# A change to a kernel

A Trainium2 kernel in raw Bass. Each change is traced through the code before it is run; then its result is given, and at the end why.

## The inputs

From the reference program:

~~~python
D_MODEL = 1024
BATCH = 1
SEQ = 1024
DEPTH = 1
DEC_BATCH = 8
DEC_SEQ = 4
PAST_LEN = 256
PAGE_SIZE = 128
H_A = 4
DK_A = 128
DV_A = 128
CONV_A = 4
DELTA_CHUNK = 64
QKV_A = 2 * H_A * DK_A + H_A * DV_A
H_B = 4
DH_B = 64
DV_B = 2 * DH_B
Q_BLOCK = 128
NUM_BUCKETS = 32
MAX_DISTANCE = 128
NEG_INF = -1e30
BRANCH_W = H_A * DV_A
D_FF = 2816
CONV_F = 3
EPS = 1e-6
SPLIT_SIZES = (QKV_A, H_A * DV_A, H_A, H_A, H_B * 2 * DH_B, H_B * 2 * DH_B, H_B * DV_B, D_MODEL, D_MODEL)
N_IN = QKV_A + H_A * DV_A + 2 * H_A + 2 * H_B * 2 * DH_B + H_B * DV_B + 2 * D_MODEL
kernel_name = 'hybrid_gdn_diffattn_convffn_step'
~~~

The reference program's inputs, by name, type and shape:

~~~text
x_prompt: float32 [1, 1024, 1024]
x_sample: float32 [8, 4, 1024]
cache_k: float32 [1, 20, 128, 4, 128]
cache_v: float32 [1, 20, 128, 4, 128]
state_delta: float32 [1, 8, 4, 128, 128]
state_conv_a: float32 [1, 8, 3, 1536]
state_conv_ffn: float32 [1, 8, 2, 5632]
page_table: int32 [8, 2]
rel_bias: float32 [32, 4]
norm_mix: float32 [1, 1024]
w_in: float32 [1, 1024, 5640]
conv_a: float32 [1, 4, 1536]
a_log: float32 [1, 4]
dt_bias: float32 [1, 4]
onorm_a: float32 [1, 128]
qnorm_b: float32 [1, 64]
knorm_b: float32 [1, 64]
lam_q1: float32 [1, 64]
lam_k1: float32 [1, 64]
lam_q2: float32 [1, 64]
lam_k2: float32 [1, 64]
subln_b: float32 [1, 128]
w_branch: float32 [1, 2, 512, 1024]
w_o: float32 [1, 1024, 1024]
norm_ffn: float32 [1, 1024]
w_up: float32 [1, 1024, 5632]
conv_f: float32 [1, 3, 5632]
conv_f_b: float32 [1, 5632]
w_down: float32 [1, 2816, 1024]
~~~

## The kernel

This version passes the check below. Parts that the changes do not touch are left out, as marked.

~~~python
import math
from contextlib import ExitStack
import numpy as np
import concourse.bass as bass
from concourse import mybir
F32 = mybir.dt.float32
F32R = mybir.dt.float32r
I32 = mybir.dt.int32
ALU = mybir.AluOpType
ACT = mybir.ActivationFunctionType
AX = mybir.AxisListType
P = 128
D = 1024
KC = D // P
SEQ = 1024
NSEQ, QN = 8, 4
NS = NSEQ * QN
T = SEQ + NS
TPAD = SEQ + 128
PT = SEQ // P
NB, BW = 3, T // 3
H = 4
DH = 128
W = H * DH
QKV = 3 * W
CA = QKV // P
# ... lines 27 to 36 left out
C_BA = QKV + W
C_Q = C_BA + 2 * H
C_K, C_V = C_Q + W, C_Q + 2 * W
C_GA = C_Q + 3 * W
C_GB = C_GA + D
LEVELS = 7
# ... lines 43 to 85 left out
class Links:
    def __init__(self, eng, sem, base=0):
        self.eng, self.sem, self.base, self.n = eng, sem, base, 0
# ... lines 89 to 107 left out
    for _ in range(3):
# ... lines 109 to 115 left out
M_END = 212800
ROW = T * 4
M_CONST = 0
M_SMALL = 11776
M_H = 12800
M_QKV = M_H + 2 * KC * TPAD * 4
M_Z = M_QKV + 2 * H * ROW + (PT + 1) * W * 4
M_OA = M_Z + H * ROW
M_OB = M_OA + 2 * H * ROW
M_BIAS = M_END - 5536
M_MIX = M_H
M_U = M_MIX + 2 * KC * ROW
# ... lines 128 to 130 left out
class Core:
    def __init__(self, nc, dram):
        self.nc, self.d, self.sems = nc, dram, []
    def put(self, name, shape, offset, dt=F32):
        return self.nc.alloc_sbuf_tensor_at(name, shape, dt, offset=SBUF + offset)
    def area(self, pre, offset, end):
        at = [offset]
        def sb(name, shape, dt=F32):
            t = self.put(f"{pre}_{name}", shape, at[0], dt)
            at[0] += -(-int(np.prod(shape[1:])) * 4 // 32) * 32
            assert at[0] <= end, (pre, name, at[0], end)
            return t
        return sb
    def ps(self, ctx, name, banks=1):
        shape = [P, 512] if banks == 1 else [P, banks, 512]
        return ctx.enter_context(self.nc.psum_tensor(name, shape, F32))
    def sem(self, name):
        self.sems.append(self.nc.alloc_semaphore(name=name))
        return self.sems[-1]
    def clear(self):
        self.nc.clear_and_free_semaphores(self.sems)
        self.sems = []
        self.nc.all_engine_barrier()
    def c(self, name, n=P):
        a, b = CONST_AT[name]
# ... lines 156 to 162 stand in the diff
            sem(n) for n in ("const_in", "small_in", "bias_rows_out", "bias_in"))
        table_ready, rows_done, rows_sb, steps, lam_e, b16_done, b16_sb = (
# ... lines 165 to 174 left out
        scratch = nc.dram_tensor("bias_rows", (H, P, ML), F32, kind="Internal").ap()
        block = ctx.enter_context(nc.Block())
# ... lines 177 to 182 stand in the diff
            for n, name in enumerate(("lam_q1", "lam_k1", "lam_q2", "lam_k2")):
                act.dma_start(lams[:, n, :], d[name].partition_broadcast(P).rearrange("p a n -> p (a n)")).then_inc(small_in, 16)
            for buf, name in ((k.qw, "qnorm_b"), (k.kw, "knorm_b"), (k.alog, "a_log"), (k.dtb, "dt_bias")):
                act.dma_start(buf[:, :], d[name].partition_broadcast(P).rearrange("p a n -> p (a n)")).then_inc(small_in, 16)
            with nc.allow_non_contiguous_dma(reason="a few columns"):
                act.dma_start(k.wmix[:, :], d["norm_mix"].rearrange("a (c p) -> p (a c)", p=P)).then_inc(small_in, 16)
# ... lines 189 to 192 left out
            act.wait_ge(steps, 4)
# ... lines 194 to 212 left out
        def _(dve):
            link = Links(dve, steps)
            link(dve.memset(rel[BUCKETS:BUCKETS + 1, :], NEG))
            dve.wait_ge(small_in, 16 * 13)
            link(dve.tensor_tensor(prod[:, :, :], lams[:, 0:4:2, :], lams[:, 1:4:2, :], ALU.mult))
            link(dve.tensor_reduce(dots[:, :], prod[:, :, :], AX.X, ALU.add))
            link(dve.tensor_copy(relb[:, :, :], over(rel[:, :], P)))
            dve.wait_ge(lam_e, 1)
            link(dve.scalar_tensor_tensor(k.lam[:, :], dots[:, 1:2], -1.0, dots[:, 0:1], ALU.mult, ALU.add))
            link(dve.tensor_scalar(k.lam[:, :], k.lam[:, :], LAM0, None, ALU.add))
            link(dve.tensor_scalar(k.subln[:, :], k.subln[:, :], 1.0 - LAM0, None, ALU.mult))
        @block.tensor
        def _(pe):
            pe.wait_ge(const_in, 16)
            pe.wait_ge(steps, 4)
            for h in range(H):
                pe.matmul(prow[h][:, 0:ML], relb[:, h, :], k.c("hot", BUCKETS + 1), start=True, stop=True).then_inc(rows_done, 1)
            pe.wait_ge(bias_in, 16 * 2 * H)
            pe.matmul(p16[:, 0:PAST + QN], k.c("spread", 4 * QN), b16[:, :], start=True, stop=True).then_inc(b16_done, 1)
# ... lines 232 to 236 left out
    if n > 1:
        body(n - 1, False, True)
# ... lines 239 to 251 stand in the diff
        sp.dma_start(self.raw[u][:, 0:src.shape[1], :], src).then_inc(self.raw_in[u], 16)
    def high(self, act, u, i, kc, first):
        act.wait_ge(self.raw_in[u], 16 * i + 16)
        if not first:
            act.wait_ge(self.used[u], i)
        act.activation(self.hi[u][:, 0:kc, :], self.raw[u][:, 0:kc, :], ACT.Copy).then_inc(self.hi_ready[u], 1)
    def low(self, dve, u, i, kc):
# ... lines 259 to 269 stand in the diff
    pe.matmul(out, w[0], a[0], start=start, stop=False)
    pe.matmul(out, w[0], a[1], start=False, stop=False)
    ins = pe.matmul(out, w[1], a[0], start=False, stop=stop)
    if stop and done is not None:
        ins.then_inc(done, 1)
def turn_stage(k):
# ... lines 276 to 306 stand in the diff
                n = n_of(t)
                eng.wait_ge(turned, t + 1)
                if t:
                    eng.wait_ge(stored, 2 * t)
                copy(k.xT[:, 4 * half:4 * half + 4, t * P:t * P + n], hd(pt[:, 2 * (t % 2) + half, :])[:, :, 0:n]).then_inc(stored, 1)
        @block.scalar
        def _(act):
            store(act, lambda o, i: act.activation(o, i, ACT.Copy), 0)
        @block.vector
        def _(dve):
            store(dve, lambda o, i: dve.tensor_copy(o, i), 1)
def norm_stage(k, pre, xT, weight, hH, hL, sb, pad):
    nc = k.nc
    with ExitStack() as ctx:
        sem = lambda n: k.sem(f"{pre}_{n}")
        squared, summed, steps, rooted, scaled, high, low, low_pool, padded = (
            sem(n) for n in ("squared", "summed", "steps", "rooted", "scaled", "high", "low", "low_pool", "padded"))
        sq = sb("sq", [P, 2, T])
        rb = sb("rb", [P, T])
# ... lines 326 to 331 stand in the diff
                if c >= 2:
                    act.wait_ge(summed, c - 1)
                act.activation(sq[:, c % 2, :], xT[:, c, :], ACT.Square).then_inc(squared, 1)
            act.wait_ge(steps, 1)
            act.activation(rb[:, :], rb[:, :], ACT.Sqrt).then_inc(rooted, 1)
            for c in range(KC):
                act.wait_ge(scaled, c + 1)
                act.activation(hH[:, c, 0:T], sq[:, c % 2, :], ACT.Copy).then_inc(high, 1)
        @block.tensor
        def _(pe):
            for c in range(KC):
                pe.wait_ge(squared, c + 1)
                for b in range(NB):
                    ins = pe.matmul(ps[:, b, 0:BW], k.c("ones"), sq[:, c % 2, b * BW:(b + 1) * BW], start=(c == 0), stop=(c == KC - 1))
                ins.then_inc(summed, 1)
        @block.gpsimd
        def _(pool):
            if pad:
                for buf in (hH, hL):
                    pool.memset(buf[:, :, T:TPAD].bitcast(F32), 0.0).then_inc(padded, 1)
            for c in range(1, KC, 2):
                pool.wait_ge(high, c + 1)
                pool.tensor_tensor(hL[:, c, 0:T], sq[:, 1, :], hH[:, c, 0:T].bitcast(F32), ALU.subtract).then_inc(low_pool, 1)
        @block.vector
        def _(dve):
# ... lines 357 to 361 left out
            def lower(c):
                dve.wait_ge(high, c + 1)
                dve.tensor_tensor(hL[:, c, 0:T], sq[:, 0, :], hH[:, c, 0:T].bitcast(F32), ALU.subtract).then_inc(low, 1)
            for c in range(KC):
                if c >= 2:
                    dve.wait_ge(*((low_pool, c // 2) if c % 2 else (low, c // 2)))
                dve.scalar_tensor_tensor(sq[:, c % 2, :], xT[:, c, :], weight[:, c:c + 1], rb[:, :], ALU.mult, ALU.mult).then_inc(scaled, 1)
                if c % 2:
                    lower(c - 1)
def conv_proj_stage(k):
    nc, d = k.nc, k.d
    R = TA - 1
    RAW = R + SEQ + NSEQ * (R + QN)
# ... lines 375 to 377 left out
    with ExitStack() as ctx:
        sem = lambda n: k.sem(f"cv_{n}")
        proj_done = [sem(f"proj{u}") for u in range(2)]
        evac_done = [sem(f"evac{u}") for u in range(2)]
# ... lines 382 to 384 left out
        saved, taps_in, taps_turned, taps_sb, zeroed, last_turned, last_sb, last_out, chain, pool_held = (
# ... lines 386 to 391 stand in the diff
        taps = sb("taps", [P, CA, NH + TA])
        last = sb("last", [P, CA, LAST])
        ps = [k.ps(ctx, f"cv_ps{u}", 3) for u in range(2)]
        pt = k.ps(ctx, "cv_pt", 2)
        samp = [raw[u][:, R + SEQ:RAW].rearrange("p (s c) -> p s c", s=NSEQ) for u in range(2)]
        samp_out = [acc[u][:, R + SEQ:RAW].rearrange("p (s c) -> p s c", s=NSEQ) for u in range(2)]
        w_cols = d["w_in"].rearrange("a (c p) n -> p (a c) n", p=P)
        rows = k.qkvT_dram.rearrange("c p n -> p c n")
        NPAIR = (CA + H) // 2
        CPAIR = CA // 2
        block = ctx.enter_context(nc.Block())
        @block.sync
        def _(sp):
# ... lines 405 to 408 left out
            def step(i, first, last_step):
                for u in range(2):
                    if not last_step:
                        w.load(sp, u, i + 1, w_cols[:, :, at((2 * i + 2 + u) * P, P)], False)
# ... lines 413 to 419 left out
            def both(i, first):
                step(i, first, False)
# ... lines 422 to 427 stand in the diff
            sp.dma_start(d["conv_a_prompt"].rearrange("a b r n -> (a b r) n"), nat[0:R, :]).then_inc(last_out, 16)
# ... lines 429 to 431 left out
        def _(pe):
            pe.wait_ge(taps_in, 32)
            for c in range(CA):
                if c >= 2:
                    pe.wait_ge(taps_sb, c - 1)
                pe.transpose(pt[:, c % 2, 0:NH + TA], nat[:, c * P:(c + 1) * P], k.c("ident", NH + TA)[:, 0:NH + TA]).then_inc(taps_turned, 1)
            def chunks(i, first):
                for u in range(2):
                    if not first:
                        pe.wait_ge(evac_done[u], i)
# ... lines 442 to 451 left out
        def _(act):
            for u in range(2):
                w.high(act, u, 0, KC, True)
            def conv(i, first, final):
                for u in range(2):
                    act.wait_ge(proj_done[u], i + 1)
# ... lines 458 to 461 left out
                    for b in range(NB):
                        lo, hi = b * BW, min(SEQ, (b + 1) * BW)
# ... lines 464 to 480 left out
        def _(pool):
            def save(i, first):
                for u in range(2):
                    hold(pool, evac_done[u], i + 1, pool_held)
                    c = 2 * i + u
                    pool.tensor_copy(flat(last[:, at(c), 0:R]), raw[u][:, SEQ:SEQ + R]).then_inc(saved, 1)
                    pool.tensor_copy(last[:, at(c), R:LAST].rearrange("p a (s c) -> p (a s) c", s=NSEQ),
                                     samp[u][:, :, QN:QN + R]).then_inc(saved, 1)
            loop(pool, CPAIR, save)
        @block.vector
        def _(dve):
# ... lines 492 to 494 left out
            for c in range(CA):
                dve.wait_ge(taps_turned, c + 1)
                dve.tensor_copy(taps[:, c, :], pt[:, c % 2, 0:NH + TA]).then_inc(taps_sb, 1)
            dve.wait_ge(taps_sb, CA)
            dve.wait_ge(zeroed, 2)
            def conv(i, first):
                link = Links(dve, chain, 2 * (TA + 1) * i)
                for u in range(2):
                    c = 2 * i + u
                    w.low(dve, u, i + 1, KC)
                    dve.wait_ge(evac_done[u], i + 1)
# ... lines 506 to 516 left out
            for g in range(CA // 4):
                dve.wait_ge(last_turned, g + 1)
                dve.tensor_copy(nat[0:LAST, g * W:(g + 1) * W], pt[0:LAST, g % 2, :]).then_inc(last_sb, 1)
def gate_proj_stage(k):
    nc, d = k.nc, k.d
    with ExitStack() as ctx:
        sem = lambda n: k.sem(f"gp_{n}")
# ... lines 524 to 531 stand in the diff
        rows = k.gate_dram.rearrange("c p n -> p c n")
# ... lines 533 to 540 stand in the diff
                        w.load(sp, u, i + 1, w_cols[:, :, at(i * P + (C_GA + u * D + P), P)], False)
                for u in range(2):
                    hold(sp, evac_done[u], i + 1, w.sp_held)
# ... lines 544 to 548 left out
        def _(pe):
            def step(i, first):
                for u in range(2):
                    if not first:
                        pe.wait_ge(evac_done[u], i)
                    w.multiply(pe, u, i, ps[u], k.hH, k.hL, KC)
            loop(pe, KC, step)
        @block.scalar
        def _(act):
            for u in range(2):
                w.high(act, u, 0, KC, True)
            def step(i, first, final):
                for u in range(2):
                    act.wait_ge(proj_done[u], i + 1)
# ... lines 563 to 568 left out
                    ins.then_inc(evac_done[u], 1)
            loop3(act, KC, step)
        @block.vector
        def _(dve):
            for u in range(2):
                w.low(dve, u, 0, KC)
            def step(i):
                for u in range(2):
                    w.low(dve, u, i, KC)
            with dve.Fori(1, KC) as i:
                step(i)
def gates_stage(k):
# ... lines 581 to 589 stand in the diff
        th, aa, mod = (sb(s, [P, PT + 1, H]) for s in ("th", "aa", "mod"))
# ... lines 591 to 599 stand in the diff
            for t in range(PT + 1):
                cols = slice(t * P, t * P + P)
                for c in range(KC):
                    three(pe, psv[:, t, :], (k.hH[:, c, cols], k.hL[:, c, cols]), (wH[:, c, :], wL[:, c, :]), c == 0, c == KC - 1,
                          proj_done if t == PT else None)
        @block.scalar
        def _(act):
            act.wait_ge(steps, 1)
            act.activation(th[:, :, :], ba[:, :, 0:H], ACT.Tanh, scale=0.5).then_inc(acts, 1)
            act.activation(k.alog[:, :], k.alog[:, :], ACT.Exp).then_inc(acts, 1)
            act.wait_ge(steps, 4)
            act.activation(mod[:, :, :], mod[:, :, :], ACT.Exp, scale=-1.0).then_inc(acts, 1)
            act.wait_ge(acts, 3)
            act.activation(mod[:, :, :], mod[:, :, :], ACT.Ln, bias=1.0).then_inc(acts, 1)
        @block.vector
        def _(dve):
            link = Links(dve, steps)
            dve.wait_ge(w_loaded, 16)
            dve.tensor_copy(wH[:, :, :], wb[:, :, :]).then_inc(split, 1)
            dve.wait_ge(split, 1)
            dve.tensor_tensor(wL[:, :, :], wb[:, :, :], wH[:, :, :].bitcast(F32), ALU.subtract).then_inc(split, 1)
            dve.wait_ge(proj_done, 1)
# ... lines 622 to 625 left out
            dve.wait_ge(acts, 4)
# ... lines 627 to 630 left out
def delta_stage(k, sample):
    nc, d = k.nc, k.d
    pre = "ds" if sample else "dp"
    n = NS if sample else P
    levels = SLEVELS if sample else LEVELS
    steps = 1 if sample else PT
    HN = H * n
    tri, neglow = ("s_triu", "s_neglow") if sample else ("triu", "neglow")
    tot = "s_same" if sample else "ones"
    with ExitStack() as ctx:
        sem = lambda s: k.sem(f"{pre}_{s}")
# ... lines 642 to 649 left out
        sb = k.area(pre, M_H, M_QKV)
# ... lines 651 to 654 left out
        gp = sb("gp", [n, HN])
# ... lines 656 to 676 left out
        ident = k.c("ident")
        block = ctx.enter_context(nc.Block())
# ... lines 679 to 993 left out
def qkv_stage(k):
    nc, d = k.nc, k.d
# ... lines 996 to 1007 stand in the diff
        ss, r, work = (sb(s, [P, G]) for s in ("ss", "r", "work"))
        nrm = sb("nrm", [P, 2, W])
        ps = [k.ps(ctx, f"qk_ps{u}") for u in range(4)]
        pt = [k.ps(ctx, f"qk_pt{u}") for u in range(2)]
        w_cols = d["w_in"].rearrange("a (c p) n -> p (a c) n", p=P)
# ... lines 1013 to 1016 left out
        block = ctx.enter_context(nc.Block())
        NT = PT + 1
# ... lines 1019 to 1027 stand in the diff
                src = nrm[0:n_of(t), (NT + t) % 2, :]
                sp.dma_start(kp[t * P:t * P + P, :] if t < PT else ks, src).then_inc(k_out[(NT + t) % 2], 16)
            sp.wait_ge(copied, 3 * NT)
            sp.dma_start(vp.rearrange("(t p) n -> p t n", p=P), k.v[:, 0:PT, :]).then_inc(v_out, 16)
            sp.dma_start(vs, k.v[0:NS, PT, :]).then_inc(v_out, 16)
# ... lines 1033 to 1036 left out
        def _(pe):
            def turn(j):
                n = n_of(j % NT)
                pe.wait_ge(normed, j + 1)
                if j >= 2:
                    pe.wait_ge(stored, j - 1)
                for h in range(H):
                    ins = pe.transpose(pt[j % 2][:, h * P:h * P + n], nrm[0:n, j % 2, h * P:h * P + P], k.c("ident", n)[:, 0:n])
                ins.then_inc(turned, 1)
            for g in range(3):
                for t in range(NT):
# ... lines 1048 to 1052 left out
                    for c in range(KC):
                        if t == 0:
                            pe.wait_ge(w_low, KC * g + c + 1)
# ... lines 1056 to 1084 left out
        def _(dve):
# ... lines 1086 to 1096 left out
            for j in range(2 * NT):
# ... lines 1098 to 1106 left out
                if j >= 2:
                    dve.wait_ge(turned, j - 1)
# ... lines 1109 to 1116 left out
def attention_steps():
    steps = [("idle",)]
    for i in range(PT):
        steps.append(("scores", i, 0))
        if i:
            steps.append(("turn", i - 1, 0))
        steps.append(("scores", i, 1))
        if i > 4:
            steps.append(("turn", i - 1, 1))
        if i:
            steps.append(("values", i - 1))
    steps += [("turn", PT - 1, 0), ("turn", PT - 1, 1), ("values", PT - 1), ("idle",), ("norm",), ("out", 0), ("out", 1), ("store",)]
    return steps
# ... lines 1130 to 1136 stand in the diff
    GROUPS = [(i, g) for i in range(PT) for g in range(0, i + 1, 4)]
    NG = len(GROUPS)
    first_group = [GROUPS.index((i, 0)) for i in range(PT)]
    ngroups = [(i + 4) // 4 for i in range(PT)]
    with ExitStack() as ctx:
        sem = lambda s: k.sem(f"dp_{s}")
        (staged, stage_in, gb_staged, identity_set, raw_turned, sums_done, gp_ready, gc_done, gc_read, row_done, negd_ready, exps_done,
         masks_done, qk_scaled, kv_scaled, qk_turned, qkT_ready, qg_ready, kk_done, m_ready, a_ready, x_done,
         xs_ready, zu_done, zl_done, level_done, w_done, w_ready, v_done, v_ready, o_done, su_done, s_ready,
         osum_done, o_scaled, o_turned, out_ready, chain, pchain, achain, state_out, held, pool_held) = (sem(s) for s in (
             "staged", "stage_in", "gb_staged", "identity_set", "raw_turned", "sums", "gp", "gc", "gc_read", "row", "negd", "exps",
# ... lines 1148 to 1155 left out
        sb = k.area("dp", M_H, M_QKV)
        stage = sb("stage", [P, CA, P])
        gb = sb("gb", [P, 2 * H])
        gp = sb("gp", [P, HN])
# ... lines 1160 to 1176 left out
        sb = k.area("at", M_OB, M_BIAS)
# ... lines 1178 to 1180 left out
        ps = k.ps(ctx, "at_ps", 2)[:, :, :].rearrange("p a n -> p (a n)")
        pt, po = (k.ps(ctx, s) for s in ("at_pt", "at_po"))
        ident = k.c("ident")
        block = ctx.enter_context(nc.Block())
# ... lines 1185 to 1187 left out
        def halves(eng, tile, beside, begin=None):
            def body(h, first):
                if begin:
# ... lines 1191 to 1199 stand in the diff
            return at(t * P, P)
        @block.sync
        def _(sp):
            rows = k.qkvT_dram.rearrange("c p n -> p c n")
            def stage_load(t, first, side):
                if not first:
                    hold(sp, raw_turned, t, staged)
                sp.dma_start(stage[:, :, :], rows[:, :, cols(t)]).then_inc(stage_in, 16)
            halves(sp, stage_load, None)
            sp.wait_ge(s_ready, PT)
            sp.dma_start(d["delta_prompt"].rearrange("a b h p n -> p (a b h) n"), S[:, :, :]).then_inc(state_out, 16)
            sp.wait_ge(state_out, 16)
        @block.gpsimd
        def _(pool):
            def tile(t, first, side):
# ... lines 1215 to 1221 left out
                for buf in (U, L):
                    pool.tensor_copy(hd(buf[:, :]), repeat(ident, H)).then_inc(identity_set, 1)
# ... lines 1224 to 1244 left out
        def _(pe):
            def beside(h, first, q):
# ... lines 1247 to 1297 left out
            def tile(t, first, side):
                LV = LEVELS
# ... lines 1300 to 1313 left out
                pe.matmul(B[3][:, 0:HN], k.c("ones"), gp[:, :], start=True, stop=True).then_inc(row_done, 1)
                side(1)
                pe.wait_ge(qk_scaled, t + 1)
                for b, nat in enumerate((qn, kn)):
                    for h in range(H):
                        ins = pe.transpose(B[b][:, h * P:h * P + P], nat[:, h * P:h * P + P], ident)
# ... lines 1320 to 1327 left out
                side(3)
                pe.wait_ge(m_ready, t + 1)
# ... lines 1330 to 1336 stand in the diff
                        s = slice(h * P, h * P + P)
                        ins = pe.matmul(B[2][:, s], m[:, s], U[:, s] if l else ident, start=True, stop=True)
# ... lines 1339 to 1344 stand in the diff
                            ins = pe.matmul(B[0][:, s], L[:, s], xs[:, s], start=True, stop=True)
                        ins.then_inc(zu_done, 1)
                        if l < LV - 1:
# ... lines 1348 to 1352 left out
                pe.wait_ge(level_done, (2 * LV - 1) * (t + 1))
# ... lines 1354 to 1388 left out
        def _(act):
            def beside(h, first, q):
# ... lines 1391 to 1417 left out
            def tile(t, first, side):
                LV = LEVELS
# ... lines 1420 to 1468 left out
        def _(dve):
# ... lines 1470 to 1474 left out
            def beside(h, first, q):
# ... lines 1476 to 1519 left out
            def tile(t, first, side):
                LV = LEVELS
# ... lines 1522 to 1594 left out
def decode_stage(k):
# ... lines 1596 to 1598 left out
    with ExitStack() as ctx:
        sem = lambda s: k.sem(f"de_{s}")
# ... lines 1601 to 1606 left out
        sb = k.area("de", M_H, M_QKV)
# ... lines 1608 to 1627 left out
        block = ctx.enter_context(nc.Block())
# ... lines 1629 to 1633 left out
        def _(sp):
            sp.dma_start(table[:, :], d["page_table"].rearrange("(a s) g -> a (s g)", a=1)).then_inc(table_in, 16)
            sp.dma_start(ob[:, :, :], k.ob_dram.rearrange("h p n -> p h n")).then_inc(ob_in, 16)
            sp.wait_ge(table_in, 16)
            for j in range(NPG):
                page = sp.value_load(table[0:1, j:j + 1], min_val=0, max_val=pool_pages - 1)
                if j >= 4:
                    sp.wait_ge(k_turned, j - 3)
                sp.dma_start(kpg[:, j % 4, :], ck[:, at(page), :].rearrange("p a n -> p (a n)")).then_inc(k_in[j % 4], 16)
                sp.dma_start(vpg[:, j, :], cv[:, at(page), :].rearrange("p a n -> p (a n)")).then_inc(v_in, 16)
        @block.tensor
        def _(pe):
            ident = k.c("ident")
# ... lines 1647 to 1694 left out
        def _(act):
            for j in range(NPG):
                act.wait_ge(k_turned, j + 1)
                if j >= 2:
                    act.wait_ge(scored, j - 1)
                act.activation(kpT[:, j % 2, :], pk[j % 2][:, :], ACT.Copy).then_inc(k_moved, 1)
            act.wait_ge(biased, 1)
            for r in range(RG):
                act.activation(X[:, r, :], X[:, r, :], ACT.Exp, bias=nmx[:, r:r + 1], scale=0.125,
                               accum_out=sums[:, r:r + 1]).then_inc(exped, 1)
# ... lines 1705 to 1752 left out
def mix_stage(k):
    nc, d = k.nc, k.d
    with ExitStack() as ctx:
        sem = lambda s: k.sem(f"mx_{s}")
        proj_done = [sem(f"proj{u}") for u in range(2)]
# ... lines 1758 to 1760 left out
        sb = k.area("mx", M_U, M_Z)
# ... lines 1762 to 1764 left out
        ps = [k.ps(ctx, f"mx_ps{u}", 3) for u in range(2)]
        b_cols = d["w_branch"].rearrange("a b (c p) n -> p (a b) c n", p=P)
        gates = k.gate_dram.rearrange("c p n -> p c n")
        block = ctx.enter_context(nc.Block())
        act_in = ((k.oaH, k.oaL), (k.obH, k.obL))
        @block.sync
        def _(sp):
            for u in range(2):
                w.load(sp, u, 0, b_cols[:, u, :, 0:P], True)
            def step(i, first, final):
                for u in range(2):
                    if not first:
                        hold(sp, gated[u], i, w.sp_held)
                    sp.dma_start(sg[u][:, :], flat(gates[:, at(i + u * KC), :])).then_inc(gate_in[u], 16)
                if not final:
                    for u in range(2):
                        w.load(sp, u, i + 1, b_cols[:, u, :, at(i * P + P, P)], False)
            loop3(sp, KC, step)
        @block.tensor
        def _(pe):
            def step(i, first):
                for u in range(2):
                    if not first:
                        pe.wait_ge(gated[u], i)
                    w.multiply(pe, u, i, ps[u], *act_in[u], H)
            loop(pe, KC, step)
        @block.scalar
        def _(act):
            for u in range(2):
                w.high(act, u, 0, H, True)
            def step(i, first, final):
                if not final:
                    for u in range(2):
                        w.high(act, u, i + 1, H, False)
                act.wait_ge(added, i + 1)
                act.activation(flat(k.mH[:, at(i), :]), mixed[0][:, :], ACT.Copy).then_inc(high, 1)
            loop3(act, KC, step)
# ... lines 1802 to 1823 left out
def out_proj_stage(k):
    nc, d = k.nc, k.d
    with ExitStack() as ctx:
        sem = lambda s: k.sem(f"wo_{s}")
        proj_done = [sem(f"proj{u}") for u in range(2)]
        added = [sem(f"added{u}") for u in range(2)]
        x_in = sem("x_in")
        w = Stream(k, "wo", k.area("wo", M_FFN, M_END), proj_done)
        ps = [k.ps(ctx, f"wo_ps{u}", 3) for u in range(2)]
        w_cols = d["w_o"].rearrange("a (c p) n -> p (a c) n", p=P)
        block = ctx.enter_context(nc.Block())
        NP = KC // 2
        @block.sync
        def _(sp):
            for u in range(2):
                w.load(sp, u, 0, w_cols[:, :, u * P:u * P + P], True)
            sp.dma_start(k.x1T[:, :, :], k.xT_dram.rearrange("c p n -> p c n")).then_inc(x_in, 16)
            with sp.Fori(1, NP) as i:
                for u in range(2):
                    w.load(sp, u, i, w_cols[:, :, at((2 * i + u) * P, P)], False)
        @block.tensor
        def _(pe):
            def step(i, first):
                for u in range(2):
                    if not first:
                        pe.wait_ge(added[u], i)
                    w.multiply(pe, u, i, ps[u], k.mH, k.mL, KC)
            loop(pe, NP, step)
        @block.scalar
        def _(act):
            def step(i, first):
                for u in range(2):
                    w.high(act, u, i, KC, first)
            loop(act, NP, step)
# ... lines 1858 to 1870 left out
def ffn_stage(k):
    nc, d = k.nc, k.d
    R = TF - 1
    RAW = R + SEQ + NSEQ * (R + QN)
# ... lines 1875 to 1879 left out
    ND = KC // 2
    with ExitStack() as ctx:
        sem = lambda n: k.sem(f"ff_{n}")
        proj_done = [sem(f"proj{u}") for u in range(2)]
        evac_done = [sem(f"evac{u}") for u in range(2)]
# ... lines 1885 to 1887 left out
        saved, taps_turned, taps_sb, last_turned, last_sb, zeroed, chain, silu_done, made, high, u_done, pool_held, dve_held = (
            sem(n) for n in ("saved", "taps_turned", "taps_sb", "last_turned", "last_sb", "zeroed", "chain", "silu", "made", "high",
                             "u", "pool_held", "dve_held"))
        UMAX = max(UPART)
        uH, uL = (k.put(f"ff_u{s}", [P, UMAX, T], M_U + i * UMAX * ROW, F32R) for i, s in enumerate("HL"))
        sb = k.area("ff", M_FFN, M_END)
        w = Stream(k, "ff", sb, proj_done)
        raw = [sb(f"conv_in{u}", [P, RAW]) for u in range(2)]
        acc = [sb(f"acc{u}", [P, RAW]) for u in range(2)]
        last = sb("last", [P, NC, LAST])
        sb = k.area("ff", M_CONST + 1024, M_SMALL)
        nat = sb("nat", [NR, 2, 4 * P])
        taps = sb("taps", [P, NC, NR])
        ps = [k.ps(ctx, f"ff_ps{u}", 3) for u in range(2)]
        pt = k.ps(ctx, "ff_pt", 2)
# ... lines 1903 to 1909 left out
        block = ctx.enter_context(nc.Block())
        parts, c0, i0 = [], 0, 0
        for n in UPART:
            parts.append((c0, n, i0))
            c0, i0 = c0 + n, i0 + n + ND
        pairs = i0
        def rest(eng, part, up, body):
            c, n, i = part
            steps, base = (n, i) if up else (ND, i + n)
# ... lines 1919 to 1959 left out
        def _(pe):
            for q in range(NQ):
# ... lines 1962 to 1964 left out
                for c in range(4):
                    ins = pe.transpose(pt[:, q % 2, c * P:c * P + NR], nat[:, q % 2, c * P:(c + 1) * P], k.c("ident", NR)[:, 0:NR])
                ins.then_inc(taps_turned, 1)
            for part in parts:
                c0, n, i0 = part
                def up(j, i, first, final):
                    for u in range(2):
                        if not first:
# ... lines 1973 to 1983 stand in the diff
                    pe.wait_ge(saved, 4 * CF)
                if q >= 2:
                    pe.wait_ge(last_sb, q - 1)
                for c in range(4):
                    ins = pe.transpose(pt[0:LAST, q % 2, c * P:c * P + P], last[:, 4 * q + c, :], k.c("ident"))
                ins.then_inc(last_turned, 1)
        @block.scalar
        def _(act):
            for u in range(2):
                w.high(act, u, 0, KC, True)
            for part in parts:
                c0, n, i0 = part
                def up(j, i, first, final):
                    for u in range(2):
                        act.wait_ge(proj_done[u], i + 1)
                        w.high(act, u, i + 1, kc_next(part, True, final), False)
                        if not first:
                            act.wait_ge(conv_done[u], j + c0)
                            act.wait_ge(saved, (j + c0) * 4 - 2 + 2 * u)
                        for b in range(NB):
                            lo, hi = b * BW, min(SEQ, (b + 1) * BW)
                            act.activation(raw[u][:, R + lo:R + hi], ps[u][:, b, 0:hi - lo], ACT.Copy)
                        act.activation(samp[u][:, :, R:R + QN], ps[u][:, NB - 1, BW - NS:BW].rearrange("p (s c) -> p s c", s=NSEQ),
                                       ACT.Copy).then_inc(evac_done[u], 1)
                    act.wait_ge(conv_done[0], j + (c0 + 1))
                    act.activation(acc[0][:, 0:OUT], acc[0][:, 0:OUT], ACT.Silu).then_inc(silu_done, 1)
                    act.wait_ge(made, j + (c0 + 1))
# ... lines 2011 to 2021 left out
        def _(pool):
            for part in parts:
                c0, n, i0 = part
                def save(j, i, first, final):
                    for u in range(2):
                        hold(pool, evac_done[u], i + 1, pool_held)
                        c = j + (c0 + u * CF)
                        pool.tensor_copy(flat(last[:, at(c), 0:R]), raw[u][:, SEQ:SEQ + R]).then_inc(saved, 1)
                        pool.tensor_copy(last[:, at(c), R:LAST].rearrange("p a (s c) -> p (a s) c", s=NSEQ),
                                         samp[u][:, :, QN:QN + R]).then_inc(saved, 1)
                rest(pool, part, True, save)
        @block.vector
        def _(dve):
# ... lines 2035 to 2045 left out
            for part in parts:
                c0, n, i0 = part
                def up(j, i, first, final):
# ... lines 2049 to 2067 left out
                    low = lambda o, a, b: dve.tensor_tensor(o, a, b.bitcast(F32), ALU.subtract).then_inc(u_done, 2)
# ... lines 2069 to 2086 left out
def out_stage(k):
    nc, d = k.nc, k.d
    with ExitStack() as ctx:
        turned, copied = k.sem("y_turned"), k.sem("y_copied")
        y_out = [k.sem(f"y_out{u}") for u in range(2)]
        y = k.put("y", [P, 2, D], M_U)
        pt = k.ps(ctx, "y_pt", 4)
        block = ctx.enter_context(nc.Block())
        n_of = lambda t: P if t < PT else NS
        @block.sync
        def _(sp):
            for t in range(PT + 1):
                sp.wait_ge(copied, 2 * (t + 1))
                dst = d["y_prompt"][0, t * P:t * P + P, :] if t < PT else d["y_sample"].rearrange("b q n -> (b q) n")
                sp.dma_start(dst, y[0:n_of(t), t % 2, :]).then_inc(y_out[t % 2], 16)
            for u in range(2):
                sp.wait_ge(y_out[u], 16 * ((PT + 2 - u) // 2))
        @block.tensor
        def _(pe):
            for t in range(PT + 1):
                n = n_of(t)
                if t >= 2:
                    pe.wait_ge(copied, 2 * (t - 1))
                for c in range(KC):
                    ins = pe.transpose(pt[0:n, 2 * (t % 2) + c // 4, c % 4 * P:c % 4 * P + P], k.x1T[:, c, t * P:t * P + n], k.c("ident"))
                ins.then_inc(turned, 1)
        def copy_out(eng, copy, half):
            for t in range(PT + 1):
                n = n_of(t)
                eng.wait_ge(turned, t + 1)
# ... lines 2117 to 2120 left out
                copy(y[0:n, t % 2, half * 512:(half + 1) * 512], pt[0:n, 2 * (t % 2) + half, :]).then_inc(copied, 1)
        @block.scalar
        def _(act):
            copy_out(act, lambda o, i: act.activation(o, i, ACT.Copy), 0)
        @block.vector
        def _(dve):
            copy_out(dve, lambda o, i: dve.tensor_copy(o, i), 1)
def layer(nc, d):
    k = Core(nc, d)
    k.const = k.put("const", [P, CONSTS.shape[1]], M_CONST)
    sb = k.area("small", M_SMALL, M_H)
# ... lines 2132 to 2137 stand in the diff
    k.sbias = k.put("sbias", [P, PAST + QN], M_BIAS + 4096)
# ... lines 2139 to 2156 stand in the diff
    mixers_stage(k)
    k.clear()
    delta_stage(k, True)
    k.clear()
    k.obH, k.obL = k.put("obH", [P, H, T], M_OB, F32R), k.put("obL", [P, H, T], M_Z, F32R)
    decode_stage(k)
    k.clear()
    k.mH, k.mL = (k.put(n, [P, KC, T], M_MIX + i * KC * ROW, F32R) for i, n in enumerate(("mH", "mL")))
    mix_stage(k)
    k.x1T = k.put("x1T", [P, KC, T], M_X1)
# ... lines 2167 to 2194 left out
~~~

## The check

Each version is built for the chip and then run in the instruction-level simulator with its race detector on. The run must end, and the outputs must be finite and agree with the reference within bounds. A version can fail by a data race, a semaphore race, a deadlock, NaN or inf, wrong values, a read of memory that it has not written, or a refusal by the build. The simulator fills memory that was never written with NaN and refuses most reads of bytes that still belong to an earlier tile.

## Change 1, to the kernel above

~~~diff
--- before.py
+++ after.py
@@ -156,7 +156,7 @@
         return self.const[0:n, a:b]
 def load_stage(k):
     nc, d = k.nc, k.d
-    sb = k.area("ld", M_H, M_BIAS)
+    sb = k.area("ld", M_H, M_QKV)
     with ExitStack() as ctx:
         sem = lambda n: k.sem(n)
         const_in, small_in, bias_rows_out, bias_in = (
@@ -177,6 +177,13 @@
         @block.sync
         def _(sp):
             sp.dma_start(k.const[:, :], d["consts"]).then_inc(const_in, 16)
+            xp = d["x_prompt"].rearrange("a (t p) n -> p (a t) n", p=P)
+            for u in range(PT // 2):
+                sp.dma_start(k.x[:, 2 * u:2 * u + 2, :], xp[:, 2 * u:2 * u + 2, :]).then_inc(k.x_in[u], 16)
+            sp.dma_start(k.x[0:NS, PT, :], d["x_sample"].rearrange("b q n -> (b q) n")).then_inc(k.x_in[PT // 2], 16)
+            w_cols = d["w_in"].rearrange("a (c p) n -> p (a c) n", p=P)
+            sp.dma_start(k.wq[:, :, :], w_cols[:, :, C_Q:C_Q + W]).then_inc(k.wq_in, 16)
+            sp.dma_start(k.wba[:, :, :], w_cols[:, :, C_BA:C_BA + 2 * H]).then_inc(k.wba_in, 16)
         @block.scalar
         def _(act):
             act.dma_start(rel[0:BUCKETS, :], d["rel_bias"]).then_inc(small_in, 16)
@@ -239,13 +246,15 @@
 def flat(ap):
     return ap.rearrange("p a n -> p (a n)")
 class Stream:
-    def __init__(self, k, pre, sb, used):
-        self.raw, self.hi, self.lo = ([sb(f"{s}{u}", [P, KC, P], dt) for u in range(2)]
-                                      for s, dt in (("raw", F32), ("hi", F32R), ("lo", F32R)))
+    def __init__(self, k, pre, sb, used, begun=None):
+        self.raw = begun[0] if begun else [sb(f"raw{u}", [P, KC, P]) for u in range(2)]
+        self.hi, self.lo = ([sb(f"{s}{u}", [P, KC, P], F32R) for u in range(2)] for s in ("hi", "lo"))
         self.raw_in, self.hi_ready, self.lo_ready = ([k.sem(f"{pre}_{s}{u}") for u in range(2)]
                                                      for s in ("raw_in", "hi_ready", "lo_ready"))
         self.sp_held = k.sem(f"{pre}_sp_held")
         self.used = used
+        if begun:
+            self.raw_in = begun[1]
     def load(self, sp, u, i, src, first):
         if not first:
             hold(sp, self.lo_ready[u], i, self.sp_held)
@@ -259,11 +268,11 @@
         dve.wait_ge(self.hi_ready[u], i + 1)
         dve.tensor_tensor(self.lo[u][:, 0:kc, :], self.raw[u][:, 0:kc, :], self.hi[u][:, 0:kc, :].bitcast(F32),
                           ALU.subtract).then_inc(self.lo_ready[u], 1)
-    def multiply(self, pe, u, i, ps, actH, actL, kc):
+    def multiply(self, pe, u, i, ps, actH, actL, kc, part=None):
         pe.wait_ge(self.lo_ready[u], i + 1)
         for b in range(NB):
             cols = slice(b * BW, (b + 1) * BW)
-            for c in range(kc):
+            for c in part or range(kc):
                 three(pe, ps[:, b, 0:BW], (self.hi[u][:, c, :], self.lo[u][:, c, :]), (actH[:, c, cols], actL[:, c, cols]),
                       c == 0, c == kc - 1, self.used[u] if b == NB - 1 else None)
 def three(pe, out, w, a, start, stop, done=None):
@@ -276,31 +285,23 @@
     nc, d = k.nc, k.d
     with ExitStack() as ctx:
         sem = lambda n: k.sem(f"tx_{n}")
-        x_in = [sem(f"x_in{u}") for u in range(2)]
-        turned, stored, spilled = (sem(s) for s in ("turned", "stored", "spilled"))
-        x = k.put("tx_x", [P, 2, D], M_QKV + KC * ROW)
+        turned, stored = (sem(s) for s in ("turned", "stored"))
         pt = k.ps(ctx, "tx_pt", 4)
         block = ctx.enter_context(nc.Block())
         n_of = lambda t: P if t < PT else NS
         @block.sync
         def _(sp):
-            for t in range(PT + 1):
-                if t >= 2:
-                    sp.wait_ge(turned, t - 1)
-                src = d["x_prompt"][0, t * P:t * P + P, :] if t < PT else d["x_sample"].rearrange("b q n -> (b q) n")
-                sp.dma_start(x[0:n_of(t), t % 2, :], src).then_inc(x_in[t % 2], 16)
             sp.wait_ge(stored, 2 * (PT + 1))
-            sp.dma_start(k.xT_dram.rearrange("c p n -> p c n"), k.xT[:, :, :]).then_inc(spilled, 16)
-            sp.wait_ge(spilled, 16)
+            sp.dma_start(k.xT_dram.rearrange("c p n -> p c n"), k.xT[:, :, :]).then_inc(k.x_spilled, 16)
         @block.tensor
         def _(pe):
             for t in range(PT + 1):
                 n = n_of(t)
-                pe.wait_ge(x_in[t % 2], 16 * (t // 2 + 1))
+                pe.wait_ge(k.x_in[t // 2], 16)
                 if t >= 2:
                     pe.wait_ge(stored, 2 * (t - 1))
                 for c in range(KC):
-                    ins = pe.transpose(pt[:, 2 * (t % 2) + c // 4, c % 4 * P:c % 4 * P + n], x[0:n, t % 2, c * P:c * P + P], k.c("ident", n)[:, 0:n])
+                    ins = pe.transpose(pt[:, 2 * (t % 2) + c // 4, c % 4 * P:c % 4 * P + n], k.x[0:n, t, c * P:c * P + P], k.c("ident", n)[:, 0:n])
                 ins.then_inc(turned, 1)
         def store(eng, copy, half):
             for t in range(PT + 1):
@@ -326,6 +327,10 @@
         ps = k.ps(ctx, f"{pre}_ps", 3)
         block = ctx.enter_context(nc.Block())
         banks = lambda ap: ap.rearrange("p (b n) -> p b n", b=NB)
+        if pad:
+            @block.sync
+            def _(sp):
+                sp.wait_ge(k.x_spilled, 16)
         @block.scalar
         def _(act):
             for c in range(KC):
@@ -386,6 +391,7 @@
             sem(n) for n in ("saved", "taps_in", "taps_turned", "taps_sb", "zeroed", "last_turned", "last_sb", "last_out", "chain", "pool_held"))
         sb = k.area("cv", M_OA, M_BIAS)
         w = Stream(k, "cv", sb, proj_done)
+        k.gate_raw = w.raw
         raw = [sb(f"conv_in{u}", [P, RAW]) for u in range(2)]
         acc = [sb(f"acc{u}", [P, RAW]) for u in range(2)]
         nat = sb("nat", [NH + TA, QKV])
@@ -422,6 +428,9 @@
                 out(i)
             loop(sp, CPAIR, both)
             step(CPAIR, False, False)
+            for u in range(2):
+                sp.wait_ge(w.lo_ready[u], NPAIR)
+                sp.dma_start(w.raw[u][:, :, :], w_cols[:, :, C_GA + u * D:C_GA + u * D + P]).then_inc(k.gate_w_in[u], 16)
             for u in range(2):
                 sp.wait_ge(rows_out[u], 32 * CPAIR)
             sp.wait_ge(last_sb, 3)
@@ -524,8 +533,8 @@
         proj_done = [sem(f"proj{u}") for u in range(2)]
         evac_done = [sem(f"evac{u}") for u in range(2)]
         rows_out = [sem(f"rows_out{u}") for u in range(2)]
-        sb = k.area("gp", M_OA, M_BIAS)
-        w = Stream(k, "gp", sb, proj_done)
+        sb = k.area("gp", M_OA + 2 * KC * P * 4, M_BIAS)
+        w = Stream(k, "gp", sb, proj_done, (k.gate_raw, k.gate_w_in))
         sig = [sb(f"sig{u}", [P, T]) for u in range(2)]
         ps = [k.ps(ctx, f"gp_ps{u}", 3) for u in range(2)]
         w_cols = d["w_in"].rearrange("a (c p) n -> p (a c) n", p=P)
@@ -533,8 +542,6 @@
         block = ctx.enter_context(nc.Block())
         @block.sync
         def _(sp):
-            for u in range(2):
-                w.load(sp, u, 0, w_cols[:, :, C_GA + u * D:C_GA + u * D + P], True)
             def step(i, first, final):
                 if not final:
                     for u in range(2):
@@ -581,9 +588,9 @@
     nc, d = k.nc, k.d
     with ExitStack() as ctx:
         sem = lambda n: k.sem(f"gt_{n}")
-        w_loaded, proj_done, steps, acts = (sem(n) for n in ("w_loaded", "proj", "steps", "acts"))
-        sb = k.area("gt", M_OA, M_BIAS)
-        wb = sb("w", [P, KC, 2 * H])
+        proj_done, steps, acts = (sem(n) for n in ("proj", "steps", "acts"))
+        sb = k.area("gt", M_BIAS - 4096, M_BIAS)
+        wb, w_loaded = k.wba, k.wba_in
         wH, wL = (sb(s, [P, KC, 2 * H], F32R) for s in ("wH", "wL"))
         split = sem("split")
         ba = sb("ba", [P, PT + 1, 2 * H])
@@ -591,9 +598,6 @@
         ps = k.ps(ctx, "gt_ps")
         psv = ps[:, 0:(PT + 1) * 2 * H].rearrange("p (t n) -> p t n", t=PT + 1)
         block = ctx.enter_context(nc.Block())
-        @block.sync
-        def _(sp):
-            sp.dma_start(wb[:, :, :], d["w_in"].rearrange("a (c p) n -> p (a c) n", p=P)[:, :, C_BA:C_BA + 2 * H]).then_inc(w_loaded, 16)
         @block.tensor
         def _(pe):
             pe.wait_ge(split, 2)
@@ -996,12 +1000,12 @@
     G = 2 * H
     with ExitStack() as ctx:
         sem = lambda s: k.sem(f"qk_{s}")
-        w_loaded, w_high, w_low = (sem(s) for s in ("w", "w_high", "w_low"))
+        w_high, w_low = (sem(s) for s in ("w_high", "w_low"))
         k_out = [sem(f"k_out{u}") for u in range(2)]
         proj_done, copied, steps, normed, turned, stored, v_out, squared, passed = (
             sem(s) for s in ("proj", "copied", "steps", "normed", "turned", "stored", "v_out", "squared", "passed"))
-        sb = k.area("qk", M_Z, M_BIAS)
-        wb = sb("w", [P, KC, W])
+        sb = k.area("qk", M_Z + KC * W * 4, M_BIAS)
+        wb, w_loaded = k.wq, k.wq_in
         wH, wL = (sb(s, [P, KC, W], F32R) for s in ("wH", "wL"))
         raw = sb("raw", [P, 2, W])
         sq = sb("sq", [P, W])
@@ -1019,9 +1023,8 @@
         n_of = lambda t: P if t < PT else NS
         @block.sync
         def _(sp):
-            for g in range(3):
-                if g:
-                    sp.wait_ge(w_low, KC * g)
+            for g in range(1, 3):
+                sp.wait_ge(w_low, KC * g)
                 sp.dma_start(wb[:, :, :], w_cols[:, :, C_Q + g * W:C_Q + (g + 1) * W]).then_inc(w_loaded, 16)
             for t in range(NT):
                 sp.wait_ge(normed, NT + t + 1)
@@ -1130,7 +1133,8 @@
 def mixers_stage(k):
     nc, d = k.nc, k.d
     HN = H * P
-    STEPS = 21
+    SHARE = (1,1,1,1, 1,1,1,1,1,1,1,1,1,1,1,1,1, 1,1,1,1)
+    STEPS = sum(SHARE)
     TPH = PT // H
     attn = attention_steps()
     assert len(attn) <= TPH * STEPS
@@ -1191,9 +1195,9 @@
                     begin(h, first)
                 for n in range(TPH):
                     def side(s):
-                        q = n * STEPS + s
-                        if q < len(attn):
-                            beside(h, first, q)
+                        for q in range(n * STEPS + sum(SHARE[:s]), n * STEPS + sum(SHARE[:s + 1])):
+                            if q < len(attn):
+                                beside(h, first, q)
                     tile(h * TPH + n, first and n == 0, side)
             loop(eng, H, body)
         def cols(t):
@@ -1330,7 +1334,7 @@
                 pe.wait_ge(kv_scaled, t + 1)
                 for l in range(LV):
                     if l:
-                        pe.wait_ge(level_done, (2 * LV - 1) * t + 2 * l)
+                        pe.wait_ge(level_done, (2 * LV - 1) * t + 2 * l - 1)
                     if l == 1:
                         pe.wait_ge(a_ready, t + 1)
                     for h in range(H):
@@ -1339,6 +1343,7 @@
                     ins.then_inc(x_done, 1)
                     side(4 if l == 0 else 3 + 2 * l)
                     if l:
+                        pe.wait_ge(level_done, (2 * LV - 1) * t + 2 * l)
                         pe.wait_ge(xs_ready, (LV - 1) * t + l)
                         for h in range(H):
                             s = slice(h * P, h * P + P)
@@ -1973,11 +1978,19 @@
                             pe.wait_ge(evac_done[u], i)
                         w.multiply(pe, u, i, ps[u], k.fH, k.fL, KC)
                 def down(j, i, first, final):
+                    if type(j) is int and j == 0:
+                        pe.wait_ge(u_done, 4 * (c0 + n - 1))
+                        for u in range(2):
+                            pe.wait_ge(evac_done[u], i)
+                            w.multiply(pe, u, i, ps[u], uH, uL, n, range(n - 1))
+                        pe.wait_ge(u_done, 4 * (c0 + n))
+                        for u in range(2):
+                            w.multiply(pe, u, i, ps[u], uH, uL, n, range(n - 1, n))
+                        return
                     for u in range(2):
                         pe.wait_ge(evac_done[u], i)
                         w.multiply(pe, u, i, ps[u], uH, uL, n)
                 rest(pe, part, True, up)
-                pe.wait_ge(u_done, 4 * (c0 + n))
                 rest(pe, part, False, down)
             for q in range(NQ):
                 if q == 0:
@@ -2132,6 +2145,7 @@
     k.qw, k.kw = (sb(n, [P, 64]) for n in ("qw", "kw"))
     k.alog, k.dtb = (sb(n, [P, H]) for n in ("alog", "dtb"))
     k.wmix, k.wffn = (sb(n, [P, KC]) for n in ("wmix", "wffn"))
+    k.wba = sb("wba", [P, KC, 2 * H])
     k.onorm, k.subln, k.lam = (sb(n, [P, 1]) for n in ("onorm", "subln", "lam"))
     k.g, k.beta = (k.put(n, [P, PT + 1, H], M_BIAS + 5216 + 160 * i) for i, n in enumerate(("g", "beta")))
     k.bias = k.put("bias", [P, H, 2 * P], M_BIAS)
@@ -2139,18 +2153,23 @@
     dram = lambda name, shape: nc.dram_tensor(name, shape, F32, kind="Internal").ap()
     k.ob_dram = dram("obT_rows", (H, P, SEQ))
     k.xT_dram, k.qkvT_dram, k.gate_dram = dram("xT_rows", (KC, P, T)), dram("qkvT_rows", (CA, P, T)), dram("gate_rows", (2 * KC, P, T))
+    k.x = k.put("x", [P, PT + 1, D], M_Z + KC * W * 4)
+    k.wq = k.put("wq", [P, KC, W], M_Z)
+    k.x_in = [k.sem(f"x_in{u}") for u in range(PT // 2 + 1)]
+    k.wq_in, k.wba_in, k.x_spilled = (k.sem(n) for n in ("wq_in", "wba_in", "x_spilled"))
     load_stage(k)
     k.hH, k.hL = (k.put(n, [P, KC, TPAD], M_H + i * KC * TPAD * 4, F32R) for i, n in enumerate(("hH", "hL")))
     k.xT = k.put("xT", [P, KC, T], M_QKV)
     turn_stage(k)
-    norm_stage(k, "n1", k.xT, k.wmix, k.hH, k.hL, k.area("n1", M_QKV + KC * ROW, M_BIAS), True)
+    norm_stage(k, "n1", k.xT, k.wmix, k.hH, k.hL, k.area("n1", M_QKV + KC * ROW, M_Z), True)
     k.qT, k.kT = (k.put(n, [P, H, T], M_QKV + i * H * ROW) for i, n in enumerate(("qT", "kT")))
     k.v = k.put("v", [P, PT + 1, W], M_QKV + 2 * H * ROW)
     qkv_stage(k)
+    gates_stage(k)
+    k.clear()
     k.zT = k.put("zT", [P, H, T], M_Z)
+    k.gate_w_in = [k.sem(f"gate_w_in{u}") for u in range(2)]
     conv_proj_stage(k)
-    k.clear()
-    gates_stage(k)
     gate_proj_stage(k)
     k.oaH, k.oaL = (k.put(n, [P, H, T], M_OA + i * H * ROW, F32R) for i, n in enumerate(("oaH", "oaL")))
     k.clear()
~~~

### Trace

1. Hunks in order.
 - `load_stage`: scratch area end moves from M_BIAS to M_QKV. sp gains five x loads (`k.x_in[0..4]`), a `k.wq` load (`wq_in`) and a `k.wba` load (`wba_in`).
 - `Stream`: optional `begun` supplies raw buffers and `raw_in`. `multiply` gains `part`.
 - `turn_stage`: x loads and the final `spilled` wait removed. PE reads `k.x[0:n, t]`. The spill increments `k.x_spilled`.
 - `norm_stage`: with `pad`, sp waits `x_spilled`.
 - `conv_proj_stage`: `k.gate_raw`, and two early gate weight loads on `gate_w_in[u]`.
 - `gate_proj_stage`: area start +8192, `begun` stream, first loads removed.
 - `gates_stage`: area of 4096 bytes under M_BIAS, weights from `k.wba`.
 - `qkv_stage`: area start +16384, weights from `k.wq`, g=0 load removed.
 - mixers: `SHARE`, `side`, and the split `level_done` wait on PE.
 - ffn PE: first `down` step split, the `u_done` wait moved inside.
 - `layer`: new tensors and semaphores, n1 area end M_Z, gates before conv, `clear` moved.

2. Map. ROW = 4224. M_H = 12800, M_QKV = 12800+73728 = 86528, M_Z = 86528+33792+18432 = 138752, M_OA = 155648, M_OB = 189440, M_BIAS = 207264. `k.wq` covers 138752..155136. `k.x` is 9*1024*4 = 36864 bytes, 155136..192000. xT is 86528..120320.

3. Does a load in flight hit scratch? Load scratch is now below 86528. The n1 area is 120320..138752: sq 8448 and rb 4224 end at 132992, below `k.wq`. hH and hL end at 86528. Nothing printed before qkv touches x or wq except their DMAs and the PE reads.

4. Small area, in bytes: qw, kw 512; alog, dtb 64 (rounded to 32 each); wmix, wffn 64; wba 8*8*4 = 256; onorm, subln, lam 96. The sum is 992 of 12800-11776 = 1024. It fits by 32 bytes.

5. x tiles. DMA u fills tiles 2u and 2u+1. PE at t=0 waits `x_in[0]`>=16, t=5 waits `x_in[2]`, t=8 waits `x_in[4]`, the sample load of 32 rows, and n=32 there. There are five semaphores with one DMA each, so 16 means everything landed. PE's reads finish before `turned`, and qkv's scratch from 155136 comes two blocks later.

6. The spill. sp waits `stored`>=18, then starts the DMA that reads xT, and nothing in turn waits for it. Can xT be overwritten first? Norm only reads xT (Square and scalar_tensor_tensor inputs). qT, at M_QKV, is written in qkv. In norm n1 `pad` is True, so sp waits `x_spilled`>=16 before its block ends, and stages were already separated by block ends alone. The later norm call's `pad` argument is left out; its partner `k.fH` is not printed with padding. Closed for n1.

7. qkv. `sb` used to hand out w first, 8*512*4 = 16384 bytes at M_Z. Now `k.wq` has that address and the remainder starts at the same 155136. `w_loaded` is `wq_in`: 16 from load, then g=1 after `w_low`>=8 and g=2 after >=16, giving 32 and 48 as before. The g=1 DMA is issued only after the lows of g=0 read wb, so the counts do not mix.

8. gates. Area 203168..207264: wH, wL 512; ba 9*8*4 = 288; th, aa, mod 160 each = 480. Total 1280. It reads hH/hL up to column 1152, padded by norm's memsets. `k.g`/`k.beta` lie above M_BIAS, outside conv's area. DVE waits `wba_in`>=16. No conv result enters it. The `clear` now follows gates; x_in, wq_in, wba_in and x_spilled have had their waits by then, and `gate_w_in` is created after it.

9. Early gate weights. Stream order is still raw0, raw1, hi, lo, so raw occupies M_OA..M_OA+8192 and the gp area begins exactly there. NPAIR = 8. sp loads index 0, then 1..6 in the loop, then `step(CPAIR, ...)` loads 7. Can the gate DMA overwrite raw while index 7 is in use? It waits `lo_ready[u]`>=8. `low` reads raw after `hi_ready`>=8, so both ACT's and DVE's reads are past; PE reads hi and lo only. The gate's `high` at i=0 waits `raw_in`>=16, which is `gate_w_in[u]`. The load of index 1 brings 32, matching 16*1+16. The column ranges equal those removed. Closed.

10. SHARE has 4+13+4 = 21 ones, so `sum(SHARE[:s])` = s and each side runs exactly one q, n*21+s, as before. On every engine the sequence is unchanged.

11. `level_done`. Thirteen increments per tile: two for each of levels 0..5, one for level 6. Level l's first product reads m and U and writes B[2]; it now waits 13t+2l-1. Is the odd count U's update, and is B[2] free? PE issues zu (marked `zu_done`) before zl, and zl is skipped at the last level, so the level's single increment there belongs to U. That puts U first where one engine does both. The products are in PSUM, which Pool cannot read, and ACT computes func(scale*in+bias), so a two-tensor update belongs on DVE, a strict FIFO per the Trainium skill's TensorE page. L's product waits for 2l, so L's reader is guarded. For l>=2, B[2]'s earlier reader is covered by the previous `xs_ready`. At l=1 the reader of level 0's x matters: if L's half were counted first, U and B[2] would both be exposed. Those DVE and Pool lines are left out. The printed lines fit U first and do not prove it.

12. Overwriting U: its level l update needs zu, which PE issues after the x product, so a later U write cannot overtake PE's read.

13. ffn `down`, j=0. PE waits `u_done`>=4*(c0+n-1), so chunks 0..n-2 are complete if each chunk adds 4 on one engine; the printed `low` lambda on DVE adds 2 and reads uH, hence follows ACT's high. `evac_done[u]`>=i frees each ps[u]. The first pass runs c=0..n-2: start at c=0 in each of three banks, no stop, so `three` does not increment. The second pass runs c=n-1: start False, stop True, and `proj_done[u]` gets its single increment at b=2. Between them the other u uses its own three banks, so no start clears bits of an open group. DVE writes chunk n-1 while PE reads other slices.

14. Can that deadlock? The early pass needs `lo_ready[u]`>=i+1, produced from `w.high(act, u, i + 1, ...)` in the last up step, which needs `proj_done` of an up step already issued by PE. For that up step ACT and DVE need nothing from this `down`. No cycle.

15. Does j=0 reach `down` as an int? If `rest` ran it inside a Fori, the `u_done` wait would vanish and PE would race with DVE. `rest` past its `steps, base` line is left out. Its body takes `first` and `final`, and `loop3` peels its last call, so peeling is the house form. An unseen point, not a finding.

16. Weighing. Addresses, counts and moved stages all close. The riskiest new access is PE's read of U, and its write of B[2], at 13t+2l-1; the zu-before-zl issue order and the lone level 6 increment support it. Next is the int test in `down`. No printed line yields a fault, so the forecast is that the version passes, with the residue on those two unseen places.

Verdict before the run: it passes the check (chance of passing: 71 in 100).

### Result

The version passed the check.

## Why change 1 passed

A near version read memory that it had not written, or went out of bounds:

~~~text
RuntimeError: Attempt to read data for sbuf tensor gp_raw0_3263 (id: 66) accessed memory that's potentially conflicting with
  - cv_raw0_2424 (line 135, 
~~~

From that version to this one:

~~~diff
--- before.py
+++ after.py
@@ -248,6 +248,6 @@
 class Stream:
     def __init__(self, k, pre, sb, used, begun=None):
-        self.raw, self.hi, self.lo = ([sb(f"{s}{u}", [P, KC, P], dt) for u in range(2)]
-                                      for s, dt in (("raw", F32), ("hi", F32R), ("lo", F32R)))
+        self.raw = begun[0] if begun else [sb(f"raw{u}", [P, KC, P]) for u in range(2)]
+        self.hi, self.lo = ([sb(f"{s}{u}", [P, KC, P], F32R) for u in range(2)] for s in ("hi", "lo"))
         self.raw_in, self.hi_ready, self.lo_ready = ([k.sem(f"{pre}_{s}{u}") for u in range(2)]
                                                      for s in ("raw_in", "hi_ready", "lo_ready"))
@@ -255,5 +255,5 @@
         self.used = used
         if begun:
-            self.raw_in = begun
+            self.raw_in = begun[1]
     def load(self, sp, u, i, src, first):
         if not first:
@@ -392,4 +392,5 @@
         sb = k.area("cv", M_OA, M_BIAS)
         w = Stream(k, "cv", sb, proj_done)
+        k.gate_raw = w.raw
         raw = [sb(f"conv_in{u}", [P, RAW]) for u in range(2)]
         acc = [sb(f"acc{u}", [P, RAW]) for u in range(2)]
@@ -533,6 +534,6 @@
         evac_done = [sem(f"evac{u}") for u in range(2)]
         rows_out = [sem(f"rows_out{u}") for u in range(2)]
-        sb = k.area("gp", M_OA, M_BIAS)
-        w = Stream(k, "gp", sb, proj_done, k.gate_w_in)
+        sb = k.area("gp", M_OA + 2 * KC * P * 4, M_BIAS)
+        w = Stream(k, "gp", sb, proj_done, (k.gate_raw, k.gate_w_in))
         sig = [sb(f"sig{u}", [P, T]) for u in range(2)]
         ps = [k.ps(ctx, f"gp_ps{u}", 3) for u in range(2)]
~~~

The easiest place to break was the gate weight prefetch inside `conv_proj_stage`. Its sync DMA writes `w.raw[u]`, a tensor of the conv stream, while the gate stream's `high` and `low` read `self.raw[u]` in a later stage.

In the near version only the semaphores were handed over (`self.raw_in = begun`). `Stream` still allocated its own raw tensors from `k.area("gp", M_OA, M_BIAS)`, so `gp_raw0` began at 155648, the address of `cv_raw0`. The bytes had been written under `cv_raw0`, and the message refuses the read of `gp_raw0` as "potentially conflicting with" it. The deciding rule is the check's own: it refuses most reads of bytes that still belong to an earlier tile, this one among them. Equal addresses do not make two tensors one.

Here `k.gate_raw = w.raw` and `self.raw = begun[0] if begun else ...` make writer and readers use one tensor. `M_OA + 2 * KC * P * 4` starts the gp area 8192 bytes higher, so hi, lo and sig avoid the two 4096-byte buffers. `sp.wait_ge(w.lo_ready[u], NPAIR)` holds each prefetch until the eighth `low` has read raw, and `k.gate_w_in` is created after the `k.clear()` that follows `gates_stage(k)`.

On a chip the near version would address the same bytes, so its failure is likely the checker's alone; not run.

The trace in hindsight. The forecast was right. Step 9 decided the critical place: 4096 bytes per raw buffer, gp area at M_OA+8192, `lo_ready[u]` at 8, `raw_in` at 16 and then 32 all recount. It never states that the reader must use the tensor the DMA wrote; step 1 has only "optional `begun` supplies raw buffers", and step 16 ranks U's early read as riskiest.



Steps 11 and 15 rested on left-out lines, and step 13 assumed that each chunk adds 4. The pass settles, for the simulator, that waiting for `2 * l - 1` leaves no race on U or `B[2]`. It likely also settles that `down` gets an int 0 and that its `u_done` counts suffice.

To carry over. When a load is moved into an earlier stage, check that the later reader uses the very tensor the DMA wrote, not a new one at the same address, and that the areas in use until that read is done keep clear of it.
